# SSD state-to-output ("off") products: 64-row matmuls straight from the C tile instead of zero-padded groups, with a new PSUM layout and new places in the head loop

A Trainium2 kernel in raw Bass, reviewed for correctness before it was run.

## The reference

~~~python
import math
import jax, jax.numpy as jnp
from jax import lax
import numpy as np
D_MODEL = 1024
BATCH = 1
SEQ = 512
DEPTH = 1
DEC_BATCH = 1
DEC_SEQ = 1024
PAST_LEN = 128
N_HEADS_ATTN = 8
QK_NOPE_DIM = 64
QK_ROPE_DIM = 32
V_HEAD_DIM = 64
Q_LORA_RANK = 256
KV_LORA_RANK = 128
ROPE_THETA = 10000.0
Q_BLOCK = 128
D_ATTN = N_HEADS_ATTN * V_HEAD_DIM
N_HEADS_SSD = 8
SSD_HEAD_DIM = 64
D_SSD = N_HEADS_SSD * SSD_HEAD_DIM
SSD_GROUPS = 2
D_STATE = 64
D_CONV = 5
CHUNK = 128
CONV_DIM = D_SSD + 2 * SSD_GROUPS * D_STATE
D_MIX = D_ATTN + D_SSD
D_IN_PROJ = Q_LORA_RANK + KV_LORA_RANK + QK_ROPE_DIM + D_SSD + CONV_DIM + 2 * N_HEADS_SSD
N_EXPERTS = 16
CAPACITY_FACTOR = 2
D_EXPERT = 2048
N_MOD = 6
EPS = 1e-6
kernel_name = 'hymba_mla_ssd_ec_moe_encoder'
def _rms(x):
    xf = x.astype(jnp.float32)
    return xf * lax.rsqrt(jnp.mean(xf * xf, axis=-1, keepdims=True) + EPS)
def _rmsnorm(x, w):
    return (_rms(x) * w.astype(jnp.float32)).astype(x.dtype)
def _rope_tables(seq, dtype):
    pos = jnp.arange(seq, dtype=jnp.float32)
    inv = 1.0 / (ROPE_THETA ** (jnp.arange(0, QK_ROPE_DIM, 2, dtype=jnp.float32) / QK_ROPE_DIM))
    ang = pos[:, None] * inv[None, :]
    return jnp.cos(ang).astype(dtype), jnp.sin(ang).astype(dtype)
def _rope(x, cos, sin):
    x1, x2 = jnp.split(x, 2, axis=-1)
    return jnp.concatenate([x1 * cos - x2 * sin, x2 * cos + x1 * sin], axis=-1)
def _mla(cq, ckv, kr, q_norm_w, w_uq, kv_norm_w, w_ukv, attn_norm_w):
    b, s, _ = cq.shape
    cos, sin = _rope_tables(s, cq.dtype)
    q = (_rmsnorm(cq, q_norm_w) @ w_uq).reshape(b, s, N_HEADS_ATTN, QK_NOPE_DIM + QK_ROPE_DIM)
    q_nope, q_rope = jnp.split(q, [QK_NOPE_DIM], axis=-1)
    q_rope = _rope(q_rope, cos[:, None, :], sin[:, None, :])
    kv = (_rmsnorm(ckv, kv_norm_w) @ w_ukv).reshape(b, s, N_HEADS_ATTN, QK_NOPE_DIM + V_HEAD_DIM)
    k_nope, v = jnp.split(kv, [QK_NOPE_DIM], axis=-1)
    k_rope = _rope(kr, cos, sin)
    scale = (QK_NOPE_DIM + QK_ROPE_DIM) ** -0.5
    nb = s // Q_BLOCK
    def to_blocks(t):
        return jnp.moveaxis(t.reshape(b, nb, Q_BLOCK, N_HEADS_ATTN, t.shape[-1]), 1, 0)
    def attend(blk):
        qn, qr = blk
        sc = jnp.einsum('bqhd,bkhd->bhqk', qn, k_nope) + jnp.einsum('bqhr,bkr->bhqk', qr, k_rope)
        p = jax.nn.softmax(sc.astype(jnp.float32) * scale, axis=-1).astype(v.dtype)
        return jnp.einsum('bhqk,bkhd->bqhd', p, v)
    o = lax.map(attend, (to_blocks(q_nope), to_blocks(q_rope)))
    o = jnp.moveaxis(o, 0, 1).reshape(b, s, D_ATTN)
    return _rmsnorm(o, attn_norm_w)
def _dwconv(u, w, bias):
    out = lax.conv_general_dilated(u, w[:, None, :], window_strides=(1,),
                                   padding=[(D_CONV // 2, D_CONV // 2)],
                                   dimension_numbers=('NWC', 'WIO', 'NWC'),
                                   feature_group_count=u.shape[-1])
    return out + bias
def _ssd_scan(x, dt, a, bm, cm):
    b, l, nh, p = x.shape
    g, n = bm.shape[2], bm.shape[3]
    r = nh // g
    nc = l // CHUNK
    x = x.astype(jnp.float32).reshape(b, nc, CHUNK, g, r, p)
    dt = dt.reshape(b, nc, CHUNK, g, r)
    bm = bm.astype(jnp.float32).reshape(b, nc, CHUNK, g, n)
    cm = cm.astype(jnp.float32).reshape(b, nc, CHUNK, g, n)
    cs = jnp.cumsum(dt * a.reshape(g, r), axis=2)
    lower = jnp.tril(jnp.ones((CHUNK, CHUNK), bool))[None, None, :, :, None, None]
    seg = cs[:, :, :, None] - cs[:, :, None, :]
    decay_in = jnp.exp(jnp.where(lower, seg, -jnp.inf))
    cb = jnp.einsum('bcqgn,bcsgn->bcqsg', cm, bm)
    m = cb[..., None] * decay_in * dt[:, :, None]
    y_diag = jnp.einsum('bcqsgr,bcsgrp->bcqgrp', m, x)
    decay_out = jnp.exp(cs[:, :, -1:] - cs)
    states = jnp.einsum('bcsgn,bcsgr,bcsgrp->bcgrpn', bm, decay_out * dt, x)
    chunk_decay = jnp.exp(cs[:, :, -1])
    def step(carry, inp):
        st, dec = inp
        return carry * dec[..., None, None] + st, carry
    init = jnp.zeros((b, g, r, p, n), jnp.float32)
    _, s_in = lax.scan(step, init, (jnp.moveaxis(states, 1, 0), jnp.moveaxis(chunk_decay, 1, 0)))
    s_in = jnp.moveaxis(s_in, 0, 1)
    y_off = jnp.einsum('bcqgn,bcgrpn->bcqgrp', cm, s_in) * jnp.exp(cs)[..., None]
    return (y_diag + y_off).reshape(b, l, nh, p)
def _ssd_mixer(z, xbc, dt_raw, conv_w, conv_b, a_log, dt_bias, d_skip, ssd_norm_w):
    b, s, _ = z.shape
    f32 = jnp.float32
    xbc = jax.nn.silu(_dwconv(xbc, conv_w, conv_b))
    xs, bm, cm = jnp.split(xbc, [D_SSD, D_SSD + SSD_GROUPS * D_STATE], axis=-1)
    xh = xs.reshape(b, s, N_HEADS_SSD, SSD_HEAD_DIM)
    bm = bm.reshape(b, s, SSD_GROUPS, D_STATE)
    cm = cm.reshape(b, s, SSD_GROUPS, D_STATE)
    dt = jax.nn.softplus(dt_raw.astype(f32).reshape(b, s, 2, N_HEADS_SSD) + dt_bias.astype(f32))
    a = -jnp.exp(a_log.astype(f32))
    flip = lambda t: jnp.flip(t, axis=1)
    y_fwd = _ssd_scan(xh, dt[:, :, 0], a[0], bm, cm)
    y_bwd = flip(_ssd_scan(flip(xh), flip(dt[:, :, 1]), a[1], flip(bm), flip(cm)))
    y = y_fwd + y_bwd + d_skip.astype(f32)[:, None] * xh.astype(f32)
    y = y.reshape(b, s, D_SSD) * jax.nn.silu(z.astype(f32))
    y = _rms(y.reshape(b, s, SSD_GROUPS, D_SSD // SSD_GROUPS)).reshape(b, s, D_SSD)
    return (y * ssd_norm_w.astype(f32)).astype(z.dtype)
def _ec_moe(h, w_router, w_gate, w_up, w_down):
    b, s, d = h.shape
    t = b * s
    tok = h.reshape(t, d)
    aff = jax.nn.softmax((tok @ w_router).astype(jnp.float32), axis=-1)
    cap = max(1, CAPACITY_FACTOR * t // N_EXPERTS)
    gate, idx = lax.top_k(aff.T, cap)
    xe = tok[idx]
    hid = jax.nn.silu(jnp.einsum('ecd,edf->ecf', xe, w_gate)) * jnp.einsum('ecd,edf->ecf', xe, w_up)
    ye = jnp.einsum('ecf,efd->ecd', hid, w_down) * gate[..., None].astype(h.dtype)
    out = jnp.zeros_like(tok).at[idx.reshape(-1)].add(ye.reshape(-1, d))
    return out.reshape(b, s, d)
def _layer(x, c, w_ada, b_ada, norm1_w, w_in, q_norm_w, w_uq, kv_norm_w, w_ukv, attn_norm_w,
           conv_w, conv_b, a_log, dt_bias, d_skip, ssd_norm_w, w_out, norm2_w,
           w_router, w_gate, w_up, w_down):
    mod = jax.nn.silu(c) @ w_ada + b_ada
    sh1, sc1, g1, sh2, sc2, g2 = jnp.split(mod[:, None, :], N_MOD, axis=-1)
    h = _rmsnorm(x, norm1_w) * (1.0 + sc1) + sh1
    proj = h @ w_in
    offs = np.cumsum([Q_LORA_RANK, KV_LORA_RANK, QK_ROPE_DIM, D_SSD, CONV_DIM]).tolist()
    cq, ckv, kr, z, xbc, dt_raw = jnp.split(proj, offs, axis=-1)
    y_attn = _mla(cq, ckv, kr, q_norm_w, w_uq, kv_norm_w, w_ukv, attn_norm_w)
    y_ssd = _ssd_mixer(z, xbc, dt_raw, conv_w, conv_b, a_log, dt_bias, d_skip, ssd_norm_w)
    x = x + g1 * (jnp.concatenate([y_attn, y_ssd], axis=-1) @ w_out)
    h = _rmsnorm(x, norm2_w) * (1.0 + sc2) + sh2
    return x + g2 * _ec_moe(h, w_router, w_gate, w_up, w_down)
def setup_inputs(seed: int = 0) -> dict:
    key = jax.random.key(seed)
    ks = jax.random.split(key, 32)
    f32 = jnp.float32
    nrm = lambda k, shape, sc: jax.random.normal(k, shape, f32) * sc
    gain = lambda k, shape: 1.0 + 0.05 * jax.random.normal(k, shape, f32)
    L = DEPTH
    dt0 = jnp.exp(jax.random.uniform(ks[14], (L, 2, N_HEADS_SSD), f32, math.log(1e-3), math.log(1e-1)))
    return {
        'x_prompt': nrm(ks[0], (BATCH, SEQ, D_MODEL), 1.0),
        'x_sample': nrm(ks[1], (DEC_BATCH, DEC_SEQ, D_MODEL), 1.0),
        'c_prompt': nrm(ks[2], (BATCH, D_MODEL), 1.0),
        'c_sample': nrm(ks[3], (DEC_BATCH, D_MODEL), 1.0),
        'w_ada': nrm(ks[4], (L, D_MODEL, N_MOD * D_MODEL), 0.5 * D_MODEL ** -0.5),
        'b_ada': nrm(ks[5], (L, N_MOD * D_MODEL), 0.01),
        'norm1_w': gain(ks[6], (L, D_MODEL)),
        'w_in': nrm(ks[7], (L, D_MODEL, D_IN_PROJ), D_MODEL ** -0.5),
        'q_norm_w': gain(ks[8], (L, Q_LORA_RANK)),
        'w_uq': nrm(ks[9], (L, Q_LORA_RANK, N_HEADS_ATTN * (QK_NOPE_DIM + QK_ROPE_DIM)), Q_LORA_RANK ** -0.5),
        'kv_norm_w': gain(ks[10], (L, KV_LORA_RANK)),
        'w_ukv': nrm(ks[11], (L, KV_LORA_RANK, N_HEADS_ATTN * (QK_NOPE_DIM + V_HEAD_DIM)), KV_LORA_RANK ** -0.5),
        'attn_norm_w': gain(ks[12], (L, D_ATTN)),
        'conv_w': nrm(ks[13], (L, D_CONV, CONV_DIM), D_CONV ** -0.5),
        'conv_b': nrm(ks[15], (L, CONV_DIM), 0.01),
        'a_log': jnp.log(jax.random.uniform(ks[16], (L, 2, N_HEADS_SSD), f32, 1.0, 16.0)),
        'dt_bias': dt0 + jnp.log(-jnp.expm1(-dt0)),
        'd_skip': gain(ks[17], (L, N_HEADS_SSD)),
        'ssd_norm_w': gain(ks[18], (L, D_SSD)),
        'w_out': nrm(ks[19], (L, D_MIX, D_MODEL), D_MIX ** -0.5),
        'norm2_w': gain(ks[20], (L, D_MODEL)),
        'w_router': nrm(ks[21], (L, D_MODEL, N_EXPERTS), D_MODEL ** -0.5),
        'w_gate': nrm(ks[22], (L, N_EXPERTS, D_MODEL, D_EXPERT), D_MODEL ** -0.5),
        'w_up': nrm(ks[23], (L, N_EXPERTS, D_MODEL, D_EXPERT), D_MODEL ** -0.5),
        'w_down': nrm(ks[24], (L, N_EXPERTS, D_EXPERT, D_MODEL), D_EXPERT ** -0.5),
        'final_norm_w': gain(ks[25], (D_MODEL,)),
    }
def reference(x_prompt, x_sample, c_prompt, c_sample, w_ada, b_ada, norm1_w, w_in,
              q_norm_w, w_uq, kv_norm_w, w_ukv, attn_norm_w, conv_w, conv_b, a_log,
              dt_bias, d_skip, ssd_norm_w, w_out, norm2_w, w_router, w_gate, w_up,
              w_down, final_norm_w):
    layer_params = (w_ada, b_ada, norm1_w, w_in, q_norm_w, w_uq, kv_norm_w, w_ukv, attn_norm_w,
                    conv_w, conv_b, a_log, dt_bias, d_skip, ssd_norm_w, w_out, norm2_w,
                    w_router, w_gate, w_up, w_down)
    def trunk(x, c):
        for i in range(DEPTH):
            x = _layer(x, c, *[prm[i] for prm in layer_params])
        return _rmsnorm(x, final_norm_w)
    y_prompt = trunk(x_prompt, c_prompt)
    y_sample = trunk(x_sample, c_sample)
    return (y_prompt, y_sample)
_drawn_inputs = setup_inputs
def setup_inputs(seed=0):
    import zlib
    import numpy as np
    out = dict(_drawn_inputs(seed))
    spreads = {}
    factors = {'b_ada': 3.719,
     'norm1_w': 3.203,
     'q_norm_w': 8.0,
     'kv_norm_w': 4.241,
     'attn_norm_w': 5.35,
     'conv_b': 8.0,
     'd_skip': 148.817,
     'ssd_norm_w': 4.385,
     'norm2_w': 5.853}
    for name, (base, spread) in spreads.items():
        noise = np.random.default_rng([zlib.crc32(name.encode()), seed]).standard_normal(out[name].shape)
        drawn = base * np.exp(spread * noise) if base else spread * noise
        out[name] = __import__('jax').numpy.asarray(drawn.astype(out[name].dtype))
    for name, factor in factors.items():
        out[name] = (out[name] * factor).astype(out[name].dtype)
    return out
~~~

## The kernel before

This version passed the check below.

Parts that the change does not touch are left out, as marked.

~~~python
from contextlib import ExitStack
import concourse.bass as bass
from concourse import mybir
ALU = mybir.AluOpType
ACT = mybir.ActivationFunctionType
AX_X = mybir.AxisListType.X
F32 = mybir.dt.float32
U32 = mybir.dt.uint32
F32R = mybir.dt.float32r
P = 128
D = 1024
KD = D // P
T_OF = (512, 1024)
NT = sum(T_OF) // P
TILES = ((0, 4), (4, 12))
NH, DN, DR, DV = 8, 64, 32, 64
DQK = DN + DR
QL, KVL = 256, 128
NS, HP, DS = 8, 64, 64
DSSD = NS * HP
CONV = DSSD + 2 * 2 * DS
KC = CONV // P
TAPS = 5
NAT = QL + KVL + DR
Z0, X0, DT0 = NAT, NAT + DSSD, NAT + DSSD + CONV
DIN = DT0 + 2 * NS
NE, FE = 16, 2048
CAP = (64, 128)
EPS = 1e-6
SCALE = float(DQK) ** -0.5
SPANS = ((0, 2, 0), (2, 4, 0), (4, 10, 1), (10, 12, 1))
COLS = {}
# ... lines 33 to 37 left out
NCOL = _at
ROW_DTB, ROW_ALOG, ROW_D, NROW = 0, 16, 32, 40
M_ID, M_LE, M_GT, M_GE, M_LT, M_ONE = range(6)
D_CSF, D_CSB, D_OUTF, D_OUTB, D_TOT = range(5)
R_Z, R_XN, R_CB, R_CT, R_SF, R_SB = 0, 512, 1024, 1280, 1408, 1664
R_DT = 1920
RW = 1984
N_LATER = TILES[1][1] - TILES[1][0]
# ... lines 46 to 83 left out
class Core:
    def __init__(self, nc, ctx, io):
        self.nc, self.ctx, self.io = nc, ctx, io
        self.banks = ctx.enter_context(nc.psum_tensor("banks", [P, 8 * 512], F32))
# ... lines 88 to 106 left out
    def sbuf(self, name, shape, dtype=F32):
        return self.ctx.enter_context(self.nc.sbuf_tensor(name, shape, dtype))
    def small(self, name, shape, dtype=F32):
        return self.stage.enter_context(self.nc.sbuf_tensor(name, shape, dtype))
    def once(self, name, shape, dtype=F32):
        if name not in self.kept:
            self.kept[name] = self.small(name, shape, dtype)
        return self.kept[name]
    def sem(self, name):
        if name not in self.sems:
            self.sems[name] = self.nc.alloc_semaphore(name)
# ... lines 118 to 132 left out
    def dram(self, name, shape):
        return self.nc.dram_tensor(name, shape, F32, kind="Internal").ap()
# ... lines 135 to 151 left out
ARENA = 44032
A_KT, A_WUQ, A_V = 0, 8192, 9728
A_KN, A_JUNKM, A_MIXT = 13824, 15360, 15872
A_QN, A_CN, A_CT2, A_ROT = 17920, 19456, 20224, 20992
A_REC, A_CBDT, A_QT = 21504, 25472, 27520
A_KROT, A_MODT, A_E = 29568, 29824, 29952
A_LATER = 31168
A_SLAB = A_NAT = A_LATER
A_P, A_PT, A_O, A_Y, A_OT = 35264, 37312, 39360, 41408, 43456
SLABS = 4
# ... lines 162 to 182 left out
NPAIR = NT // 2
LATE_ODD = (NT - 3, NT - 1)
L_DT, L_Z, L_X = NAT, NAT + 16, NAT + 16 + DSSD
F_X, F_XB1, F_XC, F_XCT, F_XNAT, F_CB, F_XW, F_BN = 0, 2048, 3608, 5144, 6680, 7192, 7704, 8728
F_SOFT, F_W, F_NAT, F_Z, F_DOUT = 8984, 9176, 9216, 9632, 10144
F_SB, F_BTZ, F_CARRY, F_STEPS, F_DTR, F_APOS = 10240, 12032, 12544, 13056, 13312, 13376
F_KJUNK, F_KT4, F_KSS = F_XC, F_XC + 1024, F_XC + 768
F_FULL = 12096
F_SLAB, F_RAW_NZ, F_RAW_X = 2048, (10240, 2048, 3904), (6144, 10240)
FRONT = 13392
E_FULL, E_XB0 = 0, 1024
E_RAW_NZ, E_RAW_DT, E_MODT = 0, 1856, 1984
E_NAT, E_WUKV, E_CQ = 0, 640, 1664
E_SUMS, E_XT = 0, 768
EARLY = 2584
# ... lines 198 to 208 left out
class EarlyKeys:
# ... lines 210 to 260 left out
    def terms(self, pool, turns, d):
# ... lines 262 to 264 left out
        for part, steps in enumerate((kept["steps_high"][:].bitcast(F32), kept["steps_low"][:])):
            ins = self.nc.gpsimd.tensor_tensor(
                kept["decay_steps"][:, part, d], core.masks[:, (M_LE, M_GE)[d], :].unsqueeze(1).broadcast_to([P, NS, P]),
                steps[:, 0, 8 * d:8 * d + 8].unsqueeze(2).broadcast_to([P, NS, P]), ALU.mult)
        ins.then_inc((self.terms_f, self.terms_b)[d], 2 - d)
    def spread_dt(self, pool, d):
        ins = self.nc.gpsimd.tensor_tensor(
            self.cbdt[d], self.core.masks[:, (M_LE, M_GE)[d], :].unsqueeze(1).broadcast_to([P, NS, P]),
            self.dt[:, 8 * d:8 * d + 8].unsqueeze(2).broadcast_to([P, NS, P]), ALU.mult)
        if d:
            ins.then_inc(self.dt_spread, 1)
    def squares(self, act):
        act.wait_ge(self.sem("kv_in0"), 16)
# ... lines 278 to 403 left out
def inputs(core, A):
# ... lines 405 to 407 left out
    E = core.early
# ... lines 409 to 477 left out
    with nc.Block() as block:
# ... lines 479 to 1037 left out
        def _(pe):
# ... lines 1039 to 1092 left out
            def nat(t):
# ... lines 1094 to 1096 left out
                pe.wait_ge(nat_free, t)
                by_token(t, b_N[:, 0:L_Z], slice(0, L_Z)).then_inc(nat_mm, 1)
            def zed(t):
                pe.wait_ge(z_free, t)
                by_token(t, b_Z, slice(L_Z, L_X)).then_inc(z_mm, 1)
            def decays(q):
                if 0 <= q < NPAIR:
# ... lines 1104 to 1128 left out
            def chunk_state(t):
                if has(t):
# ... lines 1131 to 1134 left out
                    for d in range(2):
                        for grp in range(2):
                            mm = nc.tensor.matmul(b_S3[64 * grp:64 * grp + 64, 256 * d:256 * d + 256],
                                                  bn[t % 2][:, 64 * grp:64 * grp + 64], xw[:, d, 256 * grp:256 * grp + 256],
                                                  start=True, stop=True)
                    mm.then_inc(st_mm, 1)
# ... lines 1141 to 1216 left out
def keys(core, A):
# ... lines 1218 to 1269 left out
    def on_dve(dve):
        norm = dve_steps(dve)
        def take_kv(g, i, j):
# ... lines 1273 to 1275 left out
            ropes = core.rope[:, bass.ds(i, 1)].rearrange("p o s f -> p (o s f)")
            spread = [t.unsqueeze(1).broadcast_to([P, NH, 16]) for t in rot]
            nc.vector.tensor_tensor(rot[0], kr[:, 0:16], ropes[:, 0:16], ALU.mult)
            nc.vector.tensor_tensor(rot[1], kr[:, 16:32], ropes[:, 16:32], ALU.mult)
# ... lines 1280 to 1331 left out
def mixers(core, A, r, own_keys, ahead):
# ... lines 1333 to 1349 left out
    cT = [A.at(A_CT2 + 384 * j, 3, P) for j in range(2)]
    rot = [A.at(A_ROT + P * i, NH, 16) for i in range(4)]
    junk = A.at(A_JUNKM, 512)
    mix = [A.at(A_MIXT + 1024 * j, 8, P) for j in range(2)]
    tile = [A.at(A_REC + RW * j, RW) for j in range(2)]
    z, xnat, cb, ct = ([t[:, a:b] for t in tile] for a, b in ((R_Z, R_XN), (R_XN, R_CB), (R_CB, R_CT), (R_CT, R_SF)))
    st = [[t[:, R_SF + 256 * d:R_SF + 256 * d + 256] for d in range(2)] for t in tile]
    dt, dta, dec_f, dec_b = ([t[:, R_DT + 16 * n:R_DT + 16 * n + 16] for t in tile] for n in range(4))
    r_sum = core.once("decay_steps", [P, 2, 2, NS, P], F32R)
    turns_r = core.once("triangles", [P, 2, P], F32R)
    step_hi = core.once("steps_high", [P, 2, 16], F32R)
    step_lo = core.once("steps_low", [P, 2, 16])
    e = A.at(A_E, NS, P)
    cbdt, cbdt_b = A.at(A_CBDT, NS, P), A.at(A_CBDT + 1024, NS, P)
    y = A.at(A_Y, 4, DSSD)
    ctz = core.once("c_groups", [P, 2, P])
    q_ss, q_ln, q_rstd, o_ss, o_ln, o_rstd, top, bias, s_ss, s_ln, s_rstd = (
        core.once(f"mix_{n}", [P, 2]) for n in ("q_ss", "q_ln", "q_rstd", "o_ss", "o_ln", "o_rstd", "top", "bias",
                                                    "s_ss", "s_ln", "s_rstd"))
    total = core.once("att_total", [P, 2, NH])
    inv = core.once("att_inv", [P, 2, NH])
    heads = lambda t: t.rearrange("p (h e) -> p h e", h=NS)
    cq_in, tile_in, mix_out = ([sem(f"{n}{j}") for j in range(2)] for n in ("cq_in", "ssd_tile_in", "mix_stored"))
    q_rstd_done, cq_normed, cq_turned, cqT_done, q_mm, q_copied, q_roped, q_turned, qT_done = (
        sem(n) for n in ("q_rstd", "cq_normed", "cq_turned", "cqT_done", "q_mm", "q_copied", "q_roped", "q_turned", "qT_done"))
    scored, topped, biased, exped, p_turned, pT_act, pT_dve = (
        sem(n) for n in ("scored", "topped", "biased", "exped", "p_turned", "pT_act", "pT_dve"))
    valued, oT_copied, o_back, o_done, o_rstd_done, o_normed, o_turned, o_mixed = (
        sem(n) for n in ("valued", "oT_copied", "o_back", "o_done", "o_rstd", "o_normed", "o_turned", "o_mixed"))
    act_order, o_order, rope_order, inv_done = sem("q_act_order"), sem("att_o_order"), sem("att_rope_order"), sem("att_inv")
    terms_f, terms_b, seg_mm, e_done, m_done, dt_spread, ctz_done, cbdt_order, xd_done = (
        sem(n) for n in ("terms_f", "terms_b", "seg_mm", "seg_exp", "m_done", "dt_spread", "c_groups", "cb_dt_order", "xd_done"))
    off_mm, off_done, diag_mm, y_order, gated, y_sq, s_rstd_done, y_normed, y_turned, y_mixed = (
        sem(n) for n in ("off_mm", "off_done", "diag_mm", "y_order", "y_gated", "y_sumsq", "y_rstd", "y_normed", "y_turned", "y_mixed"))
    steps_high, steps_done = sem("triangles_and_steps_high"), sem("steps_split")
    pool_turns, dve_turns = sem("mix_pool_turns"), sem("mix_dve_turns")
    b_pT, b_oT, b_x, b_y = core.ps[4:8]
    b_pT2 = [core.ps[1], core.ps[3]]
    slab, slab_rows = A.at(A_SLAB, KD, 512), A.at(A_MODT, P)
    slab_in, late_mm, late_out, late_turned, late_done = (
        sem(n) for n in ("late_slab_in", "late_rows_mm", "late_rows_out", "late_turned", "late_cols"))
    w_ada = io["w_ada"][0].rearrange("(k p) n -> p k n", p=P)
    keys_act, keys_dve, keys_pe = own_keys
    stats_ahead, norm_ahead, turn_ahead, turned_ahead = ahead
    def tiles(eng, first, body, last):
        first()
        for j in range(2):
            body(lo + j, j, j, r == 1 or j == 1, True, True)
        if n_tiles > 4:
            with eng.Fori(1, n_tiles // 2 - 1) as turn:
                for j in range(2):
                    body(turn * 2 + (lo + j), turn * 2 + j, j, True, True, True)
        for j in range(2):
            body(hi - 2 + j, n_tiles - 2 + j, j, True, j == 0, r == 0)
        last(hi - 1, 1)
    def after(i, more):
        return more or r == 0, i + 1 if more else 0
    def early(g):
        return isinstance(g, int) and g < 2
    def turn_of(g, j):
        return (g - j) * 8
    def on_sp(sp):
# ... lines 1412 to 1433 left out
        def first():
# ... lines 1435 to 1438 left out
            else:
# ... lines 1440 to 1443 left out
                load_tile(lo + 1, 1)
        def body(g, i, j, before, more, further):
            if further:
                load_cq(g + 2, j)
            if before:
                if after(i, more)[0]:
                    load_tile(g + 1, 1 - j)
                store(g - 1, 1 - j)
            if r and more:
                load_slab(i + 1)
        def last(g, j):
# ... lines 1455 to 1459 left out
    def on_act(act):
        def front(step, g, i, j):
            if step == Q_STATS:
# ... lines 1463 to 1469 left out
                nc.scalar.activation(q_rstd[:, j:j + 1], q_ln[:, j:j + 1], ACT.Exp, scale=-0.5).then_inc(q_rstd_done, 1)
            elif step == Q_TURN:
                act.wait_ge(cq_turned, g + 1)
                for k in range(2):
                    ins = nc.scalar.activation(cT[j][:, k, :], b_x[:, k * P:(k + 1) * P], ACT.Copy,
                                               scale=core.col("q_norm", k))
                ins.then_inc(cqT_done, 1)
            elif step in (Q_MM0, Q_MM1):
                part, h0, h1 = (0, 0, 5) if step == Q_MM0 else (1, 5, 8)
                act.wait_ge(q_mm, g * 2 + (part + 1))
                nc.scalar.activation(qn[j][:, h0:h1, :].rearrange("p h e -> p (h e)"),
                                     b_x[:, 0:(h1 - h0) * DQK], ACT.Copy).then_inc(q_copied, 1)
        def exps(g, h, j):
            act.wait_ge(biased, g * NH + (h + 1))
            nc.scalar.activation(prob[h % 2][:, 0:keys_n], core.banks[:, h % 2 * 1024:h % 2 * 1024 + keys_n],
                                 ACT.Exp, bias=bias[:, h % 2:h % 2 + 1], scale=SCALE,
                                 accum_out=total[:, j, h:h + 1]).then_inc(exped, 1)
# ... lines 1487 to 1497 left out
        def mix_o(g, j):
            act.wait_ge(o_turned, g + 1)
            nc.scalar.activation(mix[j][:, 0:4, :].rearrange("p c t -> p (c t)"), b_x, ACT.Copy).then_inc(o_mixed, 1)
        def seg_exp(g, grp):
            if grp == 0:
                act.wait_ge(diag_mm, g)
            act.wait_ge(seg_mm, g * 2 + (grp + 1))
            nc.scalar.activation(e[:, 4 * grp:4 * grp + 4, :], b_y.rearrange("p (h q) -> p h q", h=4),
                                 ACT.Exp).then_inc(e_done, 1)
        def y_stats(g):
            act.wait_ge(gated, g + 1)
            for grp in range(2):
                nc.scalar.activation(junk[:, 256 * grp:256 * grp + 256], y[:, 3, 256 * grp:256 * grp + 256],
                                     ACT.Square, accum_out=s_ss[:, grp:grp + 1]).then_inc(y_sq, 1)
            act.wait_ge(y_sq, g * 3 + 2)
            nc.scalar.activation(s_ln[:], s_ss[:], ACT.Ln, bias=core.eps[:, 0:1], scale=1.0 / 256).then_inc(y_sq, 1)
            act.wait_ge(y_sq, g * 3 + 3)
            nc.scalar.activation(s_rstd[:], s_ln[:], ACT.Exp, scale=-0.5).then_inc(s_rstd_done, 1)
        def mix_y(g, j):
            act.wait_ge(y_turned, g + 1)
            if not early(g):
                act.wait_ge(mix_out[j], turn_of(g, j))
            nc.scalar.activation(mix[j][:, 4:8, :].rearrange("p c t -> p (c t)"), b_y, ACT.Copy).then_inc(y_mixed, 1)
        def first():
            if r:
# ... lines 1523 to 1525 left out
            exps(lo, 0, 0)
        def body(g, i, j, before, more, further):
            follows, place = after(i, more)
            for h in range(NH):
                if before and h == 0:
# ... lines 1531 to 1535 left out
                if h < 2:
                    seg_exp(g, h)
                if h + 1 < NH:
                    exps(g, h + 1, j)
                elif more:
                    exps(g + 1, 0, 1 - j)
                if follows and h < 6:
                    front(h + 1, g + 1, place, 1 - j)
                if before and h == 2:
                    o_stats(g - 1, 1 - j)
                if not r and not more and h == 3:
                    for n in range(2):
                        stats_ahead(act, n)
# ... lines 1549 to 1552 left out
                if h == 7:
                    if not r and not more:
                        turned_ahead(act)
                    mix_y(g, j)
# ... lines 1557 to 1564 left out
    def on_dve(dve):
        def front(step, g, i, j):
            if step == Q_STATS:
                dve.wait_ge(q_rstd_done, g + 1)
                nc.vector.tensor_scalar(cn[j][:, 0:QL], cq[j], q_rstd[:, j:j + 1], None, ALU.mult).then_inc(cq_normed, 1)
            elif step == Q_ROPE:
                order = Order(dve, rope_order, g)
                dve.wait_ge(q_copied, g * 2 + 2)
                ropes = core.rope[:, bass.ds(i, 1)].rearrange("p o s f -> p (o s) f")
                cos, sin = (ropes[:, s:s + 1, :].broadcast_to([P, NH, 16]) for s in range(2))
                x1, x2 = qn[j][:, :, DN:DN + 16], qn[j][:, :, DN + 16:]
                rope(nc.vector, order.link, x1, x2, x1, x2, cos, sin, rot).then_inc(q_roped, 1)
            elif step in (Q_T0, Q_T1):
                part = step - Q_T0
                dve.wait_ge(q_turned, g * 2 + (part + 1))
                nc.vector.tensor_copy(qT[j][0:DQK, 4 * part:4 * part + 4, :],
                                      b_x[0:DQK, :].rearrange("p (h t) -> p h t", h=4)).then_inc(qT_done, 1)
        def tops(g, h):
            dve.wait_ge(scored, g * NH + (h + 1))
            nc.vector.tensor_reduce(top[:, h % 2:h % 2 + 1], core.banks[:, h % 2 * 1024:h % 2 * 1024 + keys_n],
                                    AX_X, ALU.max).then_inc(topped, 1)
            dve.wait_ge(topped, g * NH + (h + 1))
            nc.vector.tensor_scalar(bias[:, h % 2:h % 2 + 1], top[:, h % 2:h % 2 + 1], -SCALE, None,
                                    ALU.mult).then_inc(biased, 1)
        def steps(g, j):
            dve.wait_ge(tile_in[j], turn_of(g, j) + 16)
            if not early(g):
                dve.wait_ge(terms_b, g - 1)
            nc.vector.tensor_copy(step_hi[:, j], dta[j]).then_inc(steps_high, 1)
            dve.wait_ge(steps_high, g + 3)
            nc.vector.tensor_tensor(step_lo[:, j], dta[j], step_hi[:, j].bitcast(F32), ALU.subtract).then_inc(steps_done, 1)
        def terms(g, j, part):
            dve.wait_ge(steps_done, g + 1)
            dve.wait_ge(seg_mm, g * 2)
            nc.vector.tensor_tensor(r_sum[:, part, 0], core.masks[:, M_LE, :].unsqueeze(1).broadcast_to([P, NS, P]),
                                    (step_hi[:].bitcast(F32), step_lo[:])[part][:, j, 0:8].unsqueeze(2)
                                    .broadcast_to([P, NS, P]), ALU.mult).then_inc(terms_f, 1)
        def join_dt(g):
            dve.wait_ge(dt_spread, g * 2 + 1)
            nc.vector.tensor_tensor(cbdt, cbdt, cbdt_b, ALU.add).then_inc(cbdt_order, 1)
        def c_groups(g, j):
            dve.wait_ge(tile_in[j], turn_of(g, j) + 16)
            nc.vector.tensor_copy(ctz[0:64, 0, :], ct[j][0:64, :])
            nc.vector.tensor_copy(ctz[64:128, 1, :], ct[j][64:128, :]).then_inc(ctz_done, 1)
            dve.wait_ge(cbdt_order, g * 2 + 1)
            by_group = cbdt.rearrange("p (a h) q -> p a h q", a=2)
            nc.vector.tensor_tensor(by_group, by_group, cb[j].rearrange("p (a q) -> p a q", a=2).unsqueeze(2)
                                    .broadcast_to([P, 2, 4, P]), ALU.mult).then_inc(cbdt_order, 1)
        def weights(g, grp):
            if grp == 0:
                dve.wait_ge(cbdt_order, g * 2 + 2)
            dve.wait_ge(e_done, g * 2 + (grp + 1))
            part = e[:, 4 * grp:4 * grp + 4, :]
            nc.vector.tensor_tensor(part, part, cbdt[:, 4 * grp:4 * grp + 4, :], ALU.mult).then_inc(m_done, 1)
        def take_off(g, j, d):
            if not r and isinstance(g, int) and g == 0 and d == 0:
                dve.wait_ge(sem("ssd_sb_out1"), 16)
            dve.wait_ge(off_mm, g * 2 + (d + 1))
            nc.vector.tensor_tensor(
                heads(y[:, d]), heads((b_y, b_x)[d]),
                (dec_f, dec_b)[d][j][:, 8 * d:8 * d + 8].unsqueeze(2).broadcast_to([P, NS, HP]),
                ALU.mult).then_inc(off_done, 1)
        def add_off(g):
            dve.wait_ge(off_done, g * 2 + 2)
            nc.vector.tensor_tensor(y[:, 0], y[:, 0], y[:, 1], ALU.add).then_inc(y_order, 1)
        def add_skip(g):
            dve.wait_ge(y_order, g * 3 + 1)
            dve.wait_ge(xd_done, g + 1)
            nc.vector.tensor_tensor(y[:, 0], y[:, 0], y[:, 2], ALU.add).then_inc(y_order, 1)
        def gate(g, j):
            dve.wait_ge(diag_mm, g + 1)
            dve.wait_ge(y_order, g * 3 + 2)
            nc.vector.tensor_tensor(y[:, 0], y[:, 0], b_y, ALU.add).then_inc(y_order, 1)
            dve.wait_ge(y_order, g * 3 + 3)
            nc.vector.tensor_tensor(y[:, 3], y[:, 0], z[j], ALU.mult).then_inc(gated, 1)
        def norm_y(g):
            dve.wait_ge(s_rstd_done, g + 1)
            for grp in range(2):
                ins = nc.vector.tensor_scalar(y[:, 0, 256 * grp:256 * grp + 256], y[:, 3, 256 * grp:256 * grp + 256],
                                              s_rstd[:, grp:grp + 1], None, ALU.mult)
            ins.then_inc(y_normed, 1)
        def divide(g, j):
            nc.vector.reciprocal(inv[:, j], total[:, j]).then_inc(inv_done, 1)
            dve.wait_ge(o_back, g + 1)
            dve.wait_ge(inv_done, g + 1)
            nc.vector.tensor_tensor(heads(o[j][:, 0]), heads(b_oT), inv[:, j].unsqueeze(2).broadcast_to([P, NH, DV]),
                                    ALU.mult).then_inc(o_done, 1)
        def norm_o(g, j):
            dve.wait_ge(o_rstd_done, g + 1)
            nc.vector.tensor_scalar(o[j][:, 1], o[j][:, 0], o_rstd[:, j:j + 1], None, ALU.mult).then_inc(o_normed, 1)
        def late_rows(n):
            dve.wait_ge(late_mm, n + 1)
            nc.vector.tensor_copy(slab_rows, b_x[:, 3 * P:4 * P]).then_inc(late_out, 1)
        def late_columns(n):
            dve.wait_ge(late_turned, n + 1)
            return mod_columns(nc, core, b_x[:, 2 * P:3 * P], n + 4).then_inc(late_done, 1)
        def first():
            if r:
                keys_dve(dve)
            else:
                nc.vector.memset(ctz[0:64, 1, :], 0.0)
                nc.vector.memset(ctz[64:128, 0, :], 0.0)
                for d in range(2):
                    nc.vector.tensor_copy(turns_r[:, d], core.masks[:, (M_GT, M_LT)[d], :]).then_inc(steps_high, 1)
            tops(lo, 0)
            if not r:
                front(Q_STATS, lo + 1, 1, 1)
                join_dt(lo)
        def body(g, i, j, before, more, further):
            follows, place = after(i, more)
            for h in range(NH):
                if h == 0:
                    c_groups(g, j)
                if before and h == 1:
                    divide(g - 1, 1 - j)
                if h in (1, 2):
                    weights(g, h - 1)
                if h == 3:
                    take_off(g, j, 0)
                if before and h == 4:
                    norm_o(g - 1, 1 - j)
                if h + 1 < NH:
                    tops(g, h + 1)
                elif more:
                    tops(g + 1, 0)
                if h == 3:
                    take_off(g, j, 1)
                if not r and not more and h == 7:
                    for n in range(2):
                        norm_ahead(dve, n)
# ... lines 1695 to 1697 left out
                nc.vector.tensor_copy(probT[h % 2][:, half:nkt, :],
                                      b_pT2[h % 2][:, 0:half * P].rearrange("p (k q) -> p k q", k=half)
                                      ).then_inc(pT_dve, 1)
                if follows and h < 6:
                    front(h + 1, g + 1, place, 1 - j)
                if follows and h == 2:
                    steps(g + 1, 1 - j)
                if follows and h == 3:
                    terms(g + 1, 1 - j, 0)
                if follows and h == 7:
                    terms(g + 1, 1 - j, 1)
                if h == 4:
                    add_off(g)
                    add_skip(g)
                if h == 5:
                    gate(g, j)
                if follows and h == 6:
                    join_dt(g + 1)
                if further and h == 7:
# ... lines 1717 to 1729 left out
    def on_pe(pe):
        def front(step, g, i, j):
            if step == Q_TURN:
# ... lines 1733 to 1739 left out
                for k in range(2):
                    mm = nc.tensor.transpose(b_x[:, k * P:(k + 1) * P], cn[j][:, k * P:(k + 1) * P], core.ident)
                mm.then_inc(cq_turned, 1)
            elif step in (Q_MM0, Q_MM1):
                part, h0, h1 = (0, 0, 5) if step == Q_MM0 else (1, 5, 8)
                if part:
# ... lines 1746 to 1748 left out
                for k in range(2):
                    mm = nc.tensor.matmul(b_x[:, 0:(h1 - h0) * DQK], cT[j][:, k, :],
                                          wuq[:, k, h0 * DQK:h1 * DQK], start=(k == 0), stop=(k == 1))
                mm.then_inc(q_mm, 1)
            elif step in (Q_T0, Q_T1):
                part = step - Q_T0
                if part:
# ... lines 1756 to 1758 left out
                for h in range(4):
                    mm = nc.tensor.transpose(b_x[0:DQK, h * P:(h + 1) * P], qn[j][:, 4 * part + h, :], core.ident)
                mm.then_inc(q_turned, 1)
        def scores(g, h, j):
            if h == 0:
                pe.wait_ge(qT_done, g * 2 + 2)
            for k0 in range(0, keys_n, 512):
                if k0 and not (isinstance(g, int) and g == lo and h < 2):
                    pe.wait_ge(pT_dve, g * NH + (h - 1))
                mm = nc.tensor.matmul(core.banks[:, h % 2 * 1024 + k0:h % 2 * 1024 + k0 + 512],
                                      qT[j][0:DQK, h, :], kT[0:DQK, h, k0:k0 + 512], start=True, stop=True)
            mm.then_inc(scored, 1)
        def turn_p(g, h, part):
            if not part:
                pe.wait_ge(exped, g * NH + (h + 1))
                if not (isinstance(g, int) and g == 0 and h == 0):
                    pe.wait_ge(pT_act, g * NH + h)
            elif keys_n == 512 and not (isinstance(g, int) and g == 0 and h < 2):
                pe.wait_ge(pT_dve, g * NH + (h - 1))
            for k in range(half):
# ... lines 1779 to 1789 left out
        def back_o(g):
# ... lines 1791 to 1793 left out
            mm.then_inc(o_back, 1)
        def turn_o(g, j, more):
            pe.wait_ge(o_normed, g + 1)
            if more:
                pe.wait_ge(qT_done, g * 2 + 6)
            for c in range(4):
                mm = nc.tensor.transpose(b_x[:, c * P:(c + 1) * P], o[j][:, 1, c * P:(c + 1) * P], core.ident)
            mm.then_inc(o_turned, 1)
        def seg(g, grp, behind):
            pe.wait_ge(terms_f, g * 2 + 2)
            pe.wait_ge(terms_b, g + 1)
            if grp:
                pe.wait_ge(e_done, g * 2 + 1)
            elif behind is not None:
                pe.wait_ge(y_mixed, behind + 1)
            for d in range(2):
                for part in range(2):
                    mm = nc.tensor.matmul(b_y, turns_r[:, d, :],
                                          r_sum[:, part, d, 4 * grp:4 * grp + 4, :].rearrange("p h q -> p (h q)"),
                                          start=d + part == 0, stop=d + part == 2)
            mm.then_inc(seg_mm, 1)
        def off(g, j, d, more):
            if d == 0:
                pe.wait_ge(e_done, g * 2 + 2)
                pe.wait_ge(ctz_done, g + 1)
            elif more:
                pe.wait_ge(q_copied, g * 2 + 4)
            else:
                pe.wait_ge(o_mixed, g - 1)
            for grp in range(2):
                mm = nc.tensor.matmul((b_y, b_x)[d][:, 256 * grp:256 * grp + 256], ctz[:, grp, :], st[j][d],
                                      start=True, stop=True)
            mm.then_inc(off_mm, 1)
        def late_products(n):
            pe.wait_ge(slab_in, n * 16 + 16)
            for k in range(KD):
                for q in range(4):
                    mm = nc.tensor.matmul(b_x[32 * q:32 * q + 2, 3 * P:4 * P], core.silu_c[:, k, :],
                                          slab[:, k, P * q:P * q + P], start=(k == 0), stop=(k == KD - 1))
            mm.then_inc(late_mm, 1)
        def late_turn(n):
            pe.wait_ge(late_out, n + 1)
            nc.tensor.transpose(b_x[:, 2 * P:3 * P], slab_rows, core.ident).then_inc(late_turned, 1)
        def diag(g, j):
            pe.wait_ge(m_done, g * 2 + 2)
            pe.wait_ge(off_done, g * 2 + 2)
            for h in range(NS):
                mm = nc.tensor.matmul(b_y[:, h * HP:(h + 1) * HP], e[:, h, :], xnat[j][:, h * HP:(h + 1) * HP],
                                      start=True, stop=True)
            mm.then_inc(diag_mm, 1)
        def turn_y(g):
            pe.wait_ge(y_normed, g + 1)
            for c in range(4):
                mm = nc.tensor.transpose(b_y[:, c * P:(c + 1) * P], y[:, 0, c * P:(c + 1) * P], core.ident)
            mm.then_inc(y_turned, 1)
        def first():
# ... lines 1850 to 1857 left out
        def body(g, i, j, before, more, further):
            follows, place = after(i, more)
            for h in range(NH):
                if h + 1 < NH:
                    scores(g, h + 1, j)
                elif more:
                    scores(g + 1, 0, 1 - j)
                if before and h == 0:
                    if not (r and isinstance(i, int) and i == 0):
                        values(g - 1, 3).then_inc(valued, 1)
                elif h in (2, 4, 6):
                    if before and h == 2:
                        pe.wait_ge(o_done, g)
                    values(g, h // 2 - 1)
                turn_p(g, h, 0)
                if h < 2:
                    seg(g, h, g - 1 if before or r else None)
                if h == 3:
                    off(g, j, 1, follows)
                if follows and h < 6:
                    front(h + 1, g + 1, place, 1 - j)
                turn_p(g, h, 1)
                if before and h == 0:
                    back_o(g - 1)
                if h == 2:
                    off(g, j, 0, follows)
                if h == 3:
                    diag(g, j)
                if before and h == 6:
                    turn_o(g - 1, 1 - j, follows)
                if h == 7:
                    if r:
                        pe.wait_ge(o_mixed, g)
                        if not (isinstance(i, int) and i == 0):
                            late_turn(i - 1)
                        late_products(i)
                    if not r and not more:
                        turn_ahead(pe)
                    turn_y(g)
        def last(g, j):
            values(g, 3).then_inc(valued, 1)
            if r:
                back_o(g)
# ... lines 1901 to 1908 left out
    def on_pool(pool):
        def terms(g, j):
            wait_apart(pool, steps_done, g + 1, pool_turns)
            wait_apart(pool, seg_mm, g * 2, pool_turns)
            for part, steps in enumerate((step_hi[:].bitcast(F32), step_lo[:])):
                ins = nc.gpsimd.tensor_tensor(r_sum[:, part, 1], core.masks[:, M_GE, :].unsqueeze(1).broadcast_to([P, NS, P]),
                                              steps[:, j, 8:16].unsqueeze(2).broadcast_to([P, NS, P]), ALU.mult)
            ins.then_inc(terms_b, 1)
        def spread_dt(g, j, d):
            nc.gpsimd.tensor_tensor((cbdt, cbdt_b)[d], core.masks[:, (M_LE, M_GE)[d], :].unsqueeze(1).broadcast_to([P, NS, P]),
                                    dt[j][:, 8 * d:8 * d + 8].unsqueeze(2).broadcast_to([P, NS, P]),
                                    ALU.mult).then_inc(dt_spread, 1)
        def body(g, i, j, before, more, further):
            wait_apart(pool, gated, g, pool_turns)
            if not r and isinstance(g, int) and g == 0:
                wait_apart(pool, sem("ssd_sb_out1"), 16, pool_turns)
            nc.gpsimd.tensor_tensor(heads(y[:, 2]), heads(xnat[j]),
                                    core.rows[:, ROW_D:ROW_D + 8].unsqueeze(2).broadcast_to([P, NS, HP]),
                                    ALU.mult).then_inc(xd_done, 1)
            if after(i, more)[0]:
                terms(g + 1, 1 - j)
                wait_apart(pool, diag_mm, g + 1, pool_turns)
# ... lines 1931 to 1964 left out
A_WO, A_MT, A_WR = 0, 9216, 10240
A_LOG = 10496
A_OX = 11776
A_GROW = A_OX + 9216
A_AFF = A_GROW + 2048
A_RANK = A_AFF + 1024
OUT = A_RANK + 6 * 128
def aff_rows(A, n):
    return A.at(A_AFF + 512 * n, 512)
def row_of(nc, bank, columns, k, request, ident):
    return nc.tensor.matmul(bank[:, k % 4 * P:(k % 4 + 1) * P], columns.broadcast_to([P, P]), ident,
                            start=True, stop=True)
def output(core, A):
# ... lines 1978 to 2304 left out
CT = sum(CAP)
SPLIT = ((1, 0, CAP[1]), (0, CAP[1], CT))
FS = FE // 512
UNITS = [(kind, fc) for fc in range(4) for kind in (0, 1)] + [(2, fc) for fc in range(4)]
NU = len(UNITS)
PAIRS = [(kind, half) for half in range(2) for kind in (0, 1)] + [(2, 0), (2, 1)]
E_WEIGHT, E_IOTA, E_SLOT = E_XT, E_XT + 1024, E_XT + 1152
E_STAT = E_XT + 1168
BY_ACT = (1, 3, 5, 7)
LEAD, LEAD_HIGH = 8, 10
BEFORE_LOW, BEFORE_HIGH = 3, 6
def experts(core, A):
# ... lines 2317 to 2341 left out
    STEPS = 4 * FS
# ... lines 2343 to 2777 left out
SHARED = 8192
AFTER_INPUTS = ("w_ukv_in", "w_uq_in", "cq_in0", "cq_in1", "ssd_tile_in0", "ssd_sb_out0", "ssd_sb_out1",
# ... lines 2780 to 2782 left out
AFTER_ATTEND = ("mix_stored0", "mix_stored1", "mixed_in0", *(f"w_out_in{k}" for k in range(8)))
def encoder_layer(nc, io):
    with ExitStack() as ctx:
        core = Core(nc, ctx, io)
        def run(stages, *sizes):
            with ExitStack() as memory:
                parts = [(memory.enter_context(nc.sbuf_tensor(f"arena_{stages[0].__name__}", [P, size], F32)), size)
# ... lines 2790 to 2793 left out
        with ExitStack() as both:
            core.early = Arena((both.enter_context(nc.sbuf_tensor("h_or_keys_or_sums", [P, EARLY], F32)), EARLY))
            with ExitStack() as first:
                core.h_parts = [first.enter_context(nc.sbuf_tensor(f"h_parts{b}", [P, KD, 2, 256], F32R)) for b in range(2)]
                core.w_in = [first.enter_context(nc.sbuf_tensor(f"w_in_{n}", [P, KD, DIN], F32R)) for n in ("high", "low")]
            shared = (both.enter_context(nc.sbuf_tensor("keys_or_w_out", [P, SHARED], F32)), SHARED)
            with ExitStack() as weights:
                lasting = [shared, (weights.enter_context(nc.sbuf_tensor("attention", [P, A_LATER - SHARED], F32)), A_LATER - SHARED)]
                core.kept = {name: weights.enter_context(nc.sbuf_tensor(name, shape, dtype)) for name, shape, dtype in (
# ... lines 2803 to 2812 left out
_BIG = ["x_prompt", "x_sample", "w_ada", "w_in", "w_uq", "w_ukv", "w_out", "w_router", "w_gate", "w_up", "w_down"]
_OUTS = [("y_prompt", (1, 512, 1024)), ("y_sample", (1, 1024, 1024))]
# ... lines 2815 to 2831 left out
def kernel(**inputs):
# ... lines 2833 to 2838 left out
    io = {n: nc.dram_tensor(n, a.shape, mybir.dt.from_np(a.dtype), kind="ExternalInput").ap() for n, a in arrays.items()}
    for name, shape in _OUTS:
        io[name] = nc.dram_tensor(name, shape, F32, kind="ExternalOutput").ap()
# ... lines 2842 to 2845 left out
~~~

## The change

The change drops the zero-padded copy of C (`ctz`) with its memsets, its two copies per tile and its semaphore. Each group's off product now contracts only its own 64 state rows, taken from `ct[j]` and `st[j][d]`. Group 0 goes to bank `b_x` and group 1 to bank `b_y`, so the two row tiles of the array never share a bank, and each direction takes one 256-column half of both banks. All four products run at head 3, `diag` moves to head 4, and `take_off` reads both banks through `b_xy`.

~~~diff
--- before.py
+++ after.py
@@ -1361,9 +1361,8 @@
     step_lo = core.once("steps_low", [P, 2, 16])
     e = A.at(A_E, NS, P)
     cbdt, cbdt_b = A.at(A_CBDT, NS, P), A.at(A_CBDT + 1024, NS, P)
     y = A.at(A_Y, 4, DSSD)
-    ctz = core.once("c_groups", [P, 2, P])
     q_ss, q_ln, q_rstd, o_ss, o_ln, o_rstd, top, bias, s_ss, s_ln, s_rstd = (
         core.once(f"mix_{n}", [P, 2]) for n in ("q_ss", "q_ln", "q_rstd", "o_ss", "o_ln", "o_rstd", "top", "bias",
                                                     "s_ss", "s_ln", "s_rstd"))
     total = core.once("att_total", [P, 2, NH])
@@ -1376,15 +1375,16 @@
         sem(n) for n in ("scored", "topped", "biased", "exped", "p_turned", "pT_act", "pT_dve"))
     valued, oT_copied, o_back, o_done, o_rstd_done, o_normed, o_turned, o_mixed = (
         sem(n) for n in ("valued", "oT_copied", "o_back", "o_done", "o_rstd", "o_normed", "o_turned", "o_mixed"))
     act_order, o_order, rope_order, inv_done = sem("q_act_order"), sem("att_o_order"), sem("att_rope_order"), sem("att_inv")
-    terms_f, terms_b, seg_mm, e_done, m_done, dt_spread, ctz_done, cbdt_order, xd_done = (
-        sem(n) for n in ("terms_f", "terms_b", "seg_mm", "seg_exp", "m_done", "dt_spread", "c_groups", "cb_dt_order", "xd_done"))
+    terms_f, terms_b, seg_mm, e_done, m_done, dt_spread, cbdt_order, xd_done = (
+        sem(n) for n in ("terms_f", "terms_b", "seg_mm", "seg_exp", "m_done", "dt_spread", "cb_dt_order", "xd_done"))
     off_mm, off_done, diag_mm, y_order, gated, y_sq, s_rstd_done, y_normed, y_turned, y_mixed = (
         sem(n) for n in ("off_mm", "off_done", "diag_mm", "y_order", "y_gated", "y_sumsq", "y_rstd", "y_normed", "y_turned", "y_mixed"))
     steps_high, steps_done = sem("triangles_and_steps_high"), sem("steps_split")
     pool_turns, dve_turns = sem("mix_pool_turns"), sem("mix_dve_turns")
     b_pT, b_oT, b_x, b_y = core.ps[4:8]
+    b_xy = core.banks[:, 6 * 512:8 * 512].rearrange("p (a c) -> p a c", a=2)
     b_pT2 = [core.ps[1], core.ps[3]]
     slab, slab_rows = A.at(A_SLAB, KD, 512), A.at(A_MODT, P)
     slab_in, late_mm, late_out, late_turned, late_done = (
         sem(n) for n in ("late_slab_in", "late_rows_mm", "late_rows_out", "late_turned", "late_cols"))
@@ -1601,12 +1601,10 @@
                                     .broadcast_to([P, NS, P]), ALU.mult).then_inc(terms_f, 1)
         def join_dt(g):
             dve.wait_ge(dt_spread, g * 2 + 1)
             nc.vector.tensor_tensor(cbdt, cbdt, cbdt_b, ALU.add).then_inc(cbdt_order, 1)
-        def c_groups(g, j):
+        def cb_groups(g, j):
             dve.wait_ge(tile_in[j], turn_of(g, j) + 16)
-            nc.vector.tensor_copy(ctz[0:64, 0, :], ct[j][0:64, :])
-            nc.vector.tensor_copy(ctz[64:128, 1, :], ct[j][64:128, :]).then_inc(ctz_done, 1)
             dve.wait_ge(cbdt_order, g * 2 + 1)
             by_group = cbdt.rearrange("p (a h) q -> p a h q", a=2)
             nc.vector.tensor_tensor(by_group, by_group, cb[j].rearrange("p (a q) -> p a q", a=2).unsqueeze(2)
                                     .broadcast_to([P, 2, 4, P]), ALU.mult).then_inc(cbdt_order, 1)
@@ -1620,11 +1618,12 @@
             if not r and isinstance(g, int) and g == 0 and d == 0:
                 dve.wait_ge(sem("ssd_sb_out1"), 16)
             dve.wait_ge(off_mm, g * 2 + (d + 1))
             nc.vector.tensor_tensor(
-                heads(y[:, d]), heads((b_y, b_x)[d]),
-                (dec_f, dec_b)[d][j][:, 8 * d:8 * d + 8].unsqueeze(2).broadcast_to([P, NS, HP]),
-                ALU.mult).then_inc(off_done, 1)
+                y[:, d].rearrange("p (a h e) -> p a h e", a=2, h=4),
+                b_xy[:, :, 256 * d:256 * d + 256].rearrange("p a (h e) -> p a h e", h=4),
+                (dec_f, dec_b)[d][j][:, 8 * d:8 * d + 8].rearrange("p (a h) -> p a h", a=2).unsqueeze(3)
+                .broadcast_to([P, 2, 4, HP]), ALU.mult).then_inc(off_done, 1)
         def add_off(g):
             dve.wait_ge(off_done, g * 2 + 2)
             nc.vector.tensor_tensor(y[:, 0], y[:, 0], y[:, 1], ALU.add).then_inc(y_order, 1)
         def add_skip(g):
@@ -1661,10 +1660,8 @@
         def first():
             if r:
                 keys_dve(dve)
             else:
-                nc.vector.memset(ctz[0:64, 1, :], 0.0)
-                nc.vector.memset(ctz[64:128, 0, :], 0.0)
                 for d in range(2):
                     nc.vector.tensor_copy(turns_r[:, d], core.masks[:, (M_GT, M_LT)[d], :]).then_inc(steps_high, 1)
             tops(lo, 0)
             if not r:
@@ -1673,9 +1670,9 @@
         def body(g, i, j, before, more, further):
             follows, place = after(i, more)
             for h in range(NH):
                 if h == 0:
-                    c_groups(g, j)
+                    cb_groups(g, j)
                 if before and h == 1:
                     divide(g - 1, 1 - j)
                 if h in (1, 2):
                     weights(g, h - 1)
@@ -1811,20 +1808,21 @@
                     mm = nc.tensor.matmul(b_y, turns_r[:, d, :],
                                           r_sum[:, part, d, 4 * grp:4 * grp + 4, :].rearrange("p h q -> p (h q)"),
                                           start=d + part == 0, stop=d + part == 2)
             mm.then_inc(seg_mm, 1)
-        def off(g, j, d, more):
-            if d == 0:
-                pe.wait_ge(e_done, g * 2 + 2)
-                pe.wait_ge(ctz_done, g + 1)
-            elif more:
+        def off(g, j, more):
+            pe.wait_ge(e_done, g * 2 + 2)
+            pe.wait_ge(cbdt_order, g * 2 + 2)
+            if more:
                 pe.wait_ge(q_copied, g * 2 + 4)
             else:
                 pe.wait_ge(o_mixed, g - 1)
-            for grp in range(2):
-                mm = nc.tensor.matmul((b_y, b_x)[d][:, 256 * grp:256 * grp + 256], ctz[:, grp, :], st[j][d],
-                                      start=True, stop=True)
-            mm.then_inc(off_mm, 1)
+            for d in range(2):
+                for grp in range(2):
+                    states = slice(64 * grp, 64 * grp + 64)
+                    mm = nc.tensor.matmul(b_xy[:, grp, 256 * d:256 * d + 256], ct[j][states, :], st[j][d][states, :],
+                                          start=True, stop=True)
+                mm.then_inc(off_mm, 1)
         def late_products(n):
             pe.wait_ge(slab_in, n * 16 + 16)
             for k in range(KD):
                 for q in range(4):
@@ -1872,18 +1870,16 @@
                 turn_p(g, h, 0)
                 if h < 2:
                     seg(g, h, g - 1 if before or r else None)
                 if h == 3:
-                    off(g, j, 1, follows)
+                    off(g, j, follows)
+                if h == 4:
+                    diag(g, j)
                 if follows and h < 6:
                     front(h + 1, g + 1, place, 1 - j)
                 turn_p(g, h, 1)
                 if before and h == 0:
                     back_o(g - 1)
-                if h == 2:
-                    off(g, j, 0, follows)
-                if h == 3:
-                    diag(g, j)
                 if before and h == 6:
                     turn_o(g - 1, 1 - j, follows)
                 if h == 7:
                     if r:
~~~

## The check

The check is the build for the chip, then a run in the instruction-level simulator with its race detector on. The run must end, and the outputs must be finite and agree with the reference within bounds. The ways it can end:

A. it passes
B. a data race: two accesses to the same memory (SBUF, PSUM or DRAM) that nothing orders, a PSUM bank conflict among them
C. a semaphore race: a wait that different increments can meet, or an increment or clear that is not ordered with a wait and can change what the wait sees
D. deadlock or hang: instructions wait on each other for ever, whether the build finds the cycle, the simulator stops, or the run times out
E. NaN or inf turns up in an output or on the way
F. wrong values: finite, but they differ from the reference by more than the check allows
G. a read of memory that was never written or still holds another tile's data, or an access out of bounds
H. the build refuses the kernel: no space, an operand or instruction that the hardware rules do not allow, or a check of the builder such as low-precision accumulation
I. the chip stops the program with an error

## The review, before the run

**Layout.** `b_pT, b_oT, b_x, b_y = core.ps[4:8]`, so `b_x` is bank 6, `b_y` is bank 7, and `b_xy` covers exactly those two. `chunk_state` puts group `grp` on partitions `64 * grp`, so `ct[j][states, :]` against `st[j][d][states, :]` equals the old zero-padded product. Both operands start at partition 0 or 64, which is a legal row tile. Row tile 0 writes only bank 6 and row tile 1 only bank 7.

**Shapes in `take_off`.** Output, PSUM input and decay are all [P, 2, 4, 64]. Three free dimensions are already used by the `by_group` multiply. Only one input is in PSUM. Head order `(a h e)` matches the layout of `y`.

**C tile arrival.** PE no longer waits `ctz_done` but `pe.wait_ge(cbdt_order, g * 2 + 2)`. `join_dt(g)` brings that semaphore to 2g+1 and `cb_groups(g)` to 2g+2. `cb_groups` comes after `dve.wait_ge(tile_in[j], ...)` on the same engine, so the load is ordered before the matmul. Both increments come from DVE in program order, so the wait is unambiguous.

**Tile slot reuse.** PE now reads `ct[j]` directly. Those reads precede `off_mm`, `off_done`, `diag_mm` and `gated`, so a reload gated on the end of the tile stays safe.

**Banks before `off`.** Bank 7 was last read by `seg_exp`, covered by `e_done >= 2g+2`. Bank 6 was last read by the Q_MM1 copy, covered by `q_copied >= 2g+4`. On the last tile the `o_mixed` wait and DVE program order behind `cbdt_order` cover it as before.

**Banks after `off`.** `diag` waits `off_done >= 2g+2`, so both takes are finished before bank 7 is overwritten. `diag` is issued before `front(5)`, so Q_T0 cannot reach bank 6 too early.

**Deadlock.** At head 3, PE needs `exped` of head 3, `q_copied` from ACT's head 2, and `cbdt_order` from DVE's head 0. None depends on `off`. DVE's `take_off(0)` precedes `tops(g, 4)`, but PE reaches `off` without needing that reduction. At head 4, `diag` needs `take_off(1)`, which needs `off` and `scores(g, 4)`, both already issued.

**Accumulate bits.** The d=1 matmuls with `start=True` clear the bank's written-bits but leave d=0's data intact. Each product is a single matmul, so nothing accumulates onto it.

**Between the two directions: the place that deserves the least trust.** The old code put d=0 in bank 7 and d=1 in bank 6, so a take of one direction never met a write of the other. Now both directions lie in both banks: columns 0:256 for d=0, 256:512 for d=1. The increment is still per direction: `mm.then_inc(off_mm, 1)` sits inside `for d in range(2)`.

For g = 0, PE finishes d=0 and `off_mm` becomes 1. `take_off(0)` waits `off_mm >= g * 2 + (d + 1)` = 1, so DVE starts reading `b_xy[:, :, 0:256]` from banks 6 and 7, all partitions. PE goes straight on to the d=1 matmuls into `b_xy[:, grp, 256:512]` in the same banks, with no wait on `off_done`. Nothing orders that read against those writes.

DVE's preceding head-2 work normally ends earlier, leaving it parked on this wait, so the overlap also occurs in time. The columns are disjoint, but the Trainium skill's page on PSUM says that TensorE writing and VectorE reading one bank and quadrant collide even at disjoint columns. A single increment after d=1, with both takes waiting for it, would close this.

The remaining doubt is whether the detector works per bank or only per byte. Byte-wise everything is ordered.

Chances: A 18%, B 71%, C 2%, D 2%, E 1%, F 2%, G 1%, H 2%, I 1%.

Forecast: B

## The result

The version failed with a data race.

~~~text
PsumBankConflict: PSUM bank conflict (core 0): DVE READ(banks) and the earlier PE WRITE(banks) both use PSUM bank 6, partitions 0-31, and nothing orders them: the earlier instruction is PE instruction #1957 and engine DVE is only synchronized with PE instructions through #1956. Two engines may not access one 2048-byte PSUM bank within the same 32-partition quadrant at the same time, reads included and whether or not their bytes overlap (here partitions 0-127 on PE and 0-127 on DVE): the bank is one single-ported RAM per partition and the hardware does not arbitrate. On trn2 the NEFF runs to completion and NRT reports TRAINIUM_NC_ERROR_TYPE_PSUM_COLLISION (NRT_EXEC_COMPLETED_WITH_ERR, code 1004), a colliding read can return corrupted data and a colliding Activation or DVE write is mostly dropped; measured for every pairing of a PE write, an Activation read or write and a DVE read or write in one block, clean across quadrants and across banks. Order the two with a semaphore wait, or put them on different banks. (neuron-cc's scheduler fences such pairs, in a pass concourse does not run; Tile serializes the accesses to each PSUM bank.)
Prior Instruction I-7069 :  PE Matmult out=[dt.float32@banks_set+3328:[[4096, 128], [1, 256]]] in=[dt.float32@attention_set+14976:[[22976, 64], [1, 256]], dt.float32@attention_set+14592:[[22976, 64], [1, 128]]] start_tensor_calc=True stop_tensor_calc=True tile_size=(64, 128) tile_position=(0, 0) 
Current Instruction I-5576 : DVE TensorTensor wait:S[off_mm]>=1 out=[dt.float32@arena_attend_set+10240:[[12864, 128], [1, 512]]] in=[dt.float32@banks_set+3072:[[4096, 128], [512, 2], [1, 256]], dt.float32@attention_set+15264:[[22976, 128], [1, 8], [0, 64]]] op=AluOpType.mult  update:S[off_done]++1
~~~

## The repair

A later version passed the same check. Against the failing version:

~~~diff
--- before.py
+++ after.py
@@ -1611,19 +1611,19 @@
         def weights(g, grp):
             if grp == 0:
                 dve.wait_ge(cbdt_order, g * 2 + 2)
             dve.wait_ge(e_done, g * 2 + (grp + 1))
             part = e[:, 4 * grp:4 * grp + 4, :]
             nc.vector.tensor_tensor(part, part, cbdt[:, 4 * grp:4 * grp + 4, :], ALU.mult).then_inc(m_done, 1)
         def take_off(g, j, d):
             if not r and isinstance(g, int) and g == 0 and d == 0:
                 dve.wait_ge(sem("ssd_sb_out1"), 16)
-            dve.wait_ge(off_mm, g * 2 + (d + 1))
+            dve.wait_ge(off_mm, g * 2 + 2)
             nc.vector.tensor_tensor(
                 y[:, d].rearrange("p (a h e) -> p a h e", a=2, h=4),
                 b_xy[:, :, 256 * d:256 * d + 256].rearrange("p a (h e) -> p a h e", h=4),
                 (dec_f, dec_b)[d][j][:, 8 * d:8 * d + 8].rearrange("p (a h) -> p a h", a=2).unsqueeze(3)
                 .broadcast_to([P, 2, 4, HP]), ALU.mult).then_inc(off_done, 1)
         def add_off(g):
             dve.wait_ge(off_done, g * 2 + 2)
             nc.vector.tensor_tensor(y[:, 0], y[:, 0], y[:, 1], ALU.add).then_inc(y_order, 1)
         def add_skip(g):
~~~

## Why

The fault is a mismatch between the new bank layout and a wait that was kept from the old one.

Before the change, `(b_y, b_x)[d]` gave each direction its own bank: d=0 used bank 7 and d=1 used bank 6. A take of d=0 could then run beside the d=1 matmuls, and one `off_mm` increment per direction was enough. The change puts direction d into `b_xy[:, grp, 256 * d:256 * d + 256]`, so both directions now lie in both banks. The wait `dve.wait_ge(off_mm, g * 2 + (d + 1))` and the per-direction `mm.then_inc(off_mm, 1)` stayed.

The message can be decoded from the offsets:

- The PE output `banks_set+3328` is 6 × 512 + 256, which is bank 6, columns 256:512. That is d=1, grp=0.
- Its state input at 14976 is `A_REC + R_SF + 256 - SHARED` = 21504 + 1664 − 8192. Its C input at 14592 is 21504 + 1280 − 8192. Both belong to `tile[0]`, and the second is `ct[0]`.
- The DVE instruction reads from `banks_set+3072` with a step of 512 and a count of 2: columns 0:256 of banks 6 and 7. It writes arena offset 10240 = `A_Y - A_LATER`, which is `y[:, 0]`, so this is the take of d=0.
- Its wait is `S[off_mm]>=1`, and g * 2 + (d + 1) = 1 only for g = 0 and d = 0.

The order of events for g = 0:

1. PE issues the two d=0 matmuls. The second raises `off_mm` to 1. This fits PE instruction #1956, the last one that DVE is synchronized with.
2. PE goes on without a wait to d=1, grp=0, which fits #1957, and writes bank 6.
3. DVE, released by 1, reads banks 6 and 7. Nothing orders this read against #1957.

The byte ranges are disjoint, so no value is overwritten. The conflict is over the bank itself.

The repair changes one line: `dve.wait_ge(off_mm, g * 2 + 2)`. Both takes now wait for the second increment of the tile, which sits on the last d=1 matmul. MATMULs complete in program order, so all four writes to banks 6 and 7 are finished before DVE reads either bank. In the other direction, `diag` already waits `pe.wait_ge(off_done, g * 2 + 2)`, so PE writes no bank 7 columns until both takes are done. The later users of bank 6 come behind `diag` on PE. The added order is real, so this cures the fault and does not merely hide it. It also covers the d=1, grp=1 write to bank 7, which the tool did not report.

For d=1 the line's value is unchanged: 2g + 2 before and after. The dropped `ctz`, the 64-row contraction, the `cbdt_order` wait, the 4-D shape of the take and the move of `diag` to head 4 all stand in the passing version, so none of them fails the check by itself.

The message does not show by how much the two instructions overlapped in simulated time, or whether they did. On that point it says that nothing orders them. What the repair costs in time is not shown.

## On a chip

Yes, if the two overlap in time: the Trainium skill's page on PSUM reports, measured on trn2, that a TensorE write and a VectorE read in one bank and quadrant raise `PSUM_COLLISION` even at disjoint columns. The run then ends with status 1004, and the colliding read mostly gets wrong data. The code permits the overlap on every tile, but no chip run of this kernel is shown.

## The review in hindsight

The review was right in both the letter and the place. The deciding step was to compare the banks of the two directions before and after the change, and then to ask whether the increment still matched: "The increment is still per direction". It worked the case g = 0 with `off_mm` = 1, which is the pair the tool printed. Its proposed cure would also remove the first increment, with the counts waited for changed to match; the order it gives DVE is the same.

One statement went further than the code shows. "DVE's preceding head-2 work normally ends earlier, leaving it parked on this wait, so the overlap also occurs in time" assumes a timing that nothing printed proves. The missing order was enough for the forecast.

The 18 percent left for a pass came from the doubt whether the detector works per bank. The tool's text settles this: it objects "whether or not their bytes overlap".

## What to carry to other kernels

When a change moves PSUM results so that two producers share a bank, look again at every semaphore that counted them separately: a read released by the first increment can now meet the second producer's write in the same bank. Check order per bank and 32-partition quadrant, not per byte, because disjoint columns do not make a TensorE write and a VectorE read safe together. If one reader spans several banks, its wait has to cover the last write into any of them that is not itself held back until the read is done.
